# A change to a kernel

A Trainium2 kernel in Tile. Each change is traced through the code before it is run; then its result is given, and at the end why.

## The inputs

From the reference program:

~~~python
D_MODEL = 1024
BATCH = 1
SEQ = 1024
DEPTH = 1
DEC_BATCH = 1
DEC_SEQ = 256
PAST_LEN = 128
HEAD_DIM = 64
A_HEADS = 4
A_VDIM = 2 * HEAD_DIM
A_WIDTH = A_HEADS * A_VDIM
A_Q_COLS = A_HEADS * 2 * HEAD_DIM
A_K_COLS = A_HEADS * 2 * HEAD_DIM
A_V_COLS = A_HEADS * A_VDIM
B_HEADS = 8
B_KV_HEADS = 2
B_GROUP = B_HEADS // B_KV_HEADS
B_WIDTH = B_HEADS * HEAD_DIM
B_Q_COLS = B_HEADS * HEAD_DIM
B_K_COLS = B_KV_HEADS * HEAD_DIM
B_V_COLS = B_KV_HEADS * HEAD_DIM
MIX_WIDTH = A_WIDTH + B_WIDTH
IN_COLS = A_Q_COLS + A_K_COLS + A_V_COLS + B_Q_COLS + B_K_COLS + B_V_COLS
D_FF = 4 * D_MODEL
PLE_DIM = 256
GRID_W = 64
Q_BLOCK = 128
ROPE_THETA = 10000.0
ROPE_HALF = HEAD_DIM // 2
NORM_EPS = 1e-6
SUBLN_EPS = 1e-5
kernel_name = "hymba_diffattn_axialgqa_encoder"
_drawn_inputs = setup_inputs
def setup_inputs(seed: int = 0) -> dict:
    key = jax.random.key(seed)
    ks = jax.random.split(key, 24)
    f32 = jnp.float32
    def nrm(k, shape, scale):
        return jax.random.normal(k, shape, f32) * scale
    def gain(k, shape):
        return 1.0 + 0.02 * jax.random.normal(k, shape, f32)
    return {
        "x_prompt": nrm(ks[0], (BATCH, SEQ, D_MODEL), 1.0),
        "x_sample": nrm(ks[1], (DEC_BATCH, DEC_SEQ, D_MODEL), 1.0),
        "p_prompt": nrm(ks[2], (DEPTH, BATCH, SEQ, PLE_DIM), 1.0),
        "p_sample": nrm(ks[3], (DEPTH, DEC_BATCH, DEC_SEQ, PLE_DIM), 1.0),
        "w_in": nrm(ks[4], (DEPTH, D_MODEL, IN_COLS), D_MODEL ** -0.5),
        "g_mix": gain(ks[5], (DEPTH, D_MODEL)),
        "lambda_q1": nrm(ks[6], (DEPTH, HEAD_DIM), 0.1),
        "lambda_k1": nrm(ks[7], (DEPTH, HEAD_DIM), 0.1),
        "lambda_q2": nrm(ks[8], (DEPTH, HEAD_DIM), 0.1),
        "lambda_k2": nrm(ks[9], (DEPTH, HEAD_DIM), 0.1),
        "g_subln": gain(ks[10], (DEPTH, A_VDIM)),
        "g_qnorm": gain(ks[11], (DEPTH, HEAD_DIM)),
        "g_knorm": gain(ks[12], (DEPTH, HEAD_DIM)),
        "w_out": nrm(ks[13], (DEPTH, MIX_WIDTH, D_MODEL), MIX_WIDTH ** -0.5),
        "g_mlp": gain(ks[14], (DEPTH, D_MODEL)),
        "w_ff1": nrm(ks[15], (DEPTH, D_MODEL, D_FF), D_MODEL ** -0.5),
        "w_ff2": nrm(ks[16], (DEPTH, D_FF, D_MODEL), D_FF ** -0.5),
        "g_ple": gain(ks[17], (DEPTH, D_MODEL)),
        "w_ple_gate": nrm(ks[18], (DEPTH, D_MODEL, D_MODEL), D_MODEL ** -0.5),
        "w_ple_proj": nrm(ks[19], (DEPTH, PLE_DIM, D_MODEL), PLE_DIM ** -0.5),
        "g_final": gain(ks[20], (D_MODEL,)),
    }
def setup_inputs(seed=0):
    import zlib
    import numpy as np
    out = dict(_drawn_inputs(seed))
    spreads = {}
    factors = {'g_mix': 3.044,
     'lambda_q1': 4.076,
     'lambda_k2': 8.0,
     'g_subln': 4.835,
     'g_qnorm': 8.0,
     'g_knorm': 8.0,
     'g_mlp': 3.561,
     'g_ple': 8.0,
     'g_final': 2.942}
    for name, (base, spread) in spreads.items():
        noise = np.random.default_rng([zlib.crc32(name.encode()), seed]).standard_normal(out[name].shape)
        drawn = base * np.exp(spread * noise) if base else spread * noise
        out[name] = __import__('jax').numpy.asarray(drawn.astype(out[name].dtype))
    for name, factor in factors.items():
        out[name] = (out[name] * factor).astype(out[name].dtype)
    return out
~~~

## The kernel

This version passes the check below. Parts that the changes do not touch are left out, as marked.

~~~python
import collections
import contextlib
import functools
import itertools
from contextlib import ExitStack
import numpy as np
import concourse.bass as bass
import concourse.tile as tile
from concourse import mybir
from concourse.masks import make_identity
from concourse._compat import with_exitstack
F32 = mybir.dt.float32
# ... lines 13 to 18 left out
DRAM = bass.MemoryType.DRAM
P = 128
D = 1024
KD = D // P
# ... lines 23 to 26 left out
DFF = 4096
# ... lines 28 to 34 left out
def f(ap):
    return ap.bitcast(F32)
@with_exitstack
def encoder_kernel(ctx: ExitStack, tc: tile.TileContext, x, xT, pT, w_in, w_out, w_ff1, w_ff2, w_gate, w_proj,
                   g_mix, g_mlp, g_ple, g_subln, g_final, g_qn, g_kn, lams, rope, dist, y):
    nc = tc.nc
    pp2 = []
# ... lines 42 to 57 left out
    INPL = 8
    HNX = {9: 'W5'}
# ... lines 60 to 75 left out
    V, S, G, PE = nc.vector, nc.scalar, nc.gpsimd, nc.tensor
    dma = nc.sync.dma_start
    chain = []
    def load(*args):
        with tc.issue_after(chain[-1].ins) if chain else contextlib.nullcontext():
            chain[:] = [dma(*args)]
        return chain[0]
    def pool(name, bufs=1, side=None, space=None, stack=None):
        kw = dict(name=name, bufs=bufs, reuse_waits="tile")
        if side:
            kw["side"] = side
# ... lines 87 to 89 left out
    cp = pool("const", side="left")
    dp = ctx.enter_context(tc.tile_pool(name="dram", bufs=1, space=DRAM))
    qd = [dp.tile([2, P, T], F32, name=f"qd{i}") for i in range(8)]
    kd = [dp.tile([2, P, T], F32, name=f"kd{i}") for i in range(5)]
    vad = [dp.tile([T, 2, P], F32, name=f"vad{i}") for i in range(4)]
    vbd = [dp.tile([T, P], F32, name=f"vbd{i}") for i in range(2)]
    md = [dp.tile([P, 4, 2, T], F32, name=f"md{i}") for i in range(2)]
# ... lines 97 to 104 left out
    def col(name, src, n):
        t = cp.tile([P, n], F32, name=name)
        load(t, src)
# ... lines 108 to 110 left out
    gmlp = cp.tile([P, KD], F32, name="gmlp")
    neglam = cp.tile([P, 1], F32, name="neglam")
    def rsqrt(dst, src, scale, eps, tp, n, tag):
        vv = tp.tile([P, n], F32, tag=f"{tag}v", name=f"{tag}v")
        uu = tp.tile([P, n], F32, tag=f"{tag}u", name=f"{tag}u")
        V.tensor_scalar(vv, src, scale, eps, op0=ALU.mult, op1=ALU.add)
        S.activation(uu, vv, AF.Ln)
        S.activation(dst, uu, AF.Exp, scale=-0.5)
        if n == 1:
            S.activation(uu, dst, AF.Copy, scale=-0.5)
            V.scalar_tensor_tensor(vv, dst, dst, vv, op0=ALU.mult, op1=ALU.mult)
            V.scalar_tensor_tensor(dst, vv, -3.0, uu, op0=ALU.add, op1=ALU.mult)
            return
        V.tensor_tensor(uu, dst, dst, op=ALU.mult)
        V.tensor_tensor(uu, uu, vv, op=ALU.mult)
        V.tensor_scalar(uu, uu, -0.5, 1.5, op0=ALU.mult, op1=ALU.add)
        V.tensor_tensor(dst, dst, uu, op=ALU.mult)
    rstd1 = cp.tile([P, NT], F32, name="rstd1")
    def split3(ps, pairs, start=True, stop=True):
        n = len(pairs)
        for i, (a, b) in enumerate(pairs):
            PE.matmul(ps, a, b, start=start and i == 0, stop=stop and i == n - 1)
# ... lines 133 to 138 stand in the diff
        kn = 512 // n
        kw = {"bufs": WHB} if n == 256 else {}
        for kk in range(KD // kn):
            if kk in between:
                between[kk]()
            raw = rawp.tile([P, kn, n], F32, tag="raw", name=f"raw{tag}", bufs=RAWB if n == 256 else 2)
            w_dma[:] = [dma(raw, src[kk * kn * P:(kk + 1) * kn * P, c0:c0 + n].rearrange("(k p) c -> p k c", p=P))]
            a = wp.tile([P, kn, n], F32R, tag="wh", name=f"wh{tag}", **kw)
            b = wp.tile([P, kn, n], F32R, tag="wl", name=f"wl{tag}", **kw)
            S.activation(a, raw, AF.Copy)
            lo_eng.tensor_tensor(b, raw, f(a[:]), op=ALU.subtract)
# ... lines 150 to 153 left out
    def slot(tag, shape, dt, name):
        return slot_pool[tag].tile(shape, dt, tag=tag, name=name, bufs=1)
    def open_slots(pool_, tags):
        for tag in tags:
            slot_pool[tag] = pool_
            size = {"H": 2560, "L": 2560, "W": 1024, "Q": 1280, "T": 512}[tag[0]]
            slot(tag, [P, size], F32, tag)
    open_slots(pool("fz", side="left"), ["Q0", "Q1"])
    xs = ExitStack()
    xp = pool("xp", side="right", stack=xs)
    wp = pool("wp", side="right", bufs=WPB, stack=xs)
    rawp = pool("rawp", side="right", bufs=2, stack=xs)
    zp = pool("zp", side="right", bufs=2, stack=xs)
# ... lines 167 to 170 left out
    bp = pool("bp", side="left", bufs=2, stack=bs)
# ... lines 172 to 175 left out
    def weave(main, side, ratio, stop=False):
        owed = 0.0
        for c in main:
            owed += c * ratio
            while owed > 0 and side is not None:
                d = next(side, None)
                if d is None:
                    side = None
                    if stop:
                        return
                    break
                if d == 0.0:
                    break
                owed -= d
        if side is not None:
            drain(side)
    def drain(gen):
        for _ in gen:
            pass
    def mm_gen(ps, pairs, step=6):
        n = len(pairs)
        for i, (a, b) in enumerate(pairs):
            PE.matmul(ps, a, b, start=i == 0, stop=i == n - 1)
            if i % step == step - 1:
                yield step * ps.free_size() * 0.422
        if n % step:
            yield (n % step) * ps.free_size() * 0.422
    def load_x(t0, n, ks=KD, k1=0, kn=4, dma=dma, tag="xr"):
        for k0 in range(k1, k1 + ks, kn):
            xr = bp.tile([P, kn, n], F32, tag=tag, name="xr", bufs=2)
            dma(xr, xT[k0 * P:(k0 + kn) * P, t0:t0 + n].rearrange("(k p) t -> p k t", p=P))
            for k in range(k0, k0 + kn):
                S.activation(xh[:, k, t0:t0 + n], xr[:, k - k0], AF.Copy, scale=gmix[:, k:k + 1])
                V.scalar_tensor_tensor(xl[:, k, t0:t0 + n], xr[:, k - k0], gmix[:, k:k + 1], f(xh[:, k, t0:t0 + n]),
                                       op0=ALU.mult, op1=ALU.subtract)
    def stats_x(t0, n, dma=dma):
        for t in range(t0 // P, (t0 + n) // P):
            xt = bp.tile([P, D], F32, tag="xt", name="xt", bufs=2)
            dma(xt, x[t * P:(t + 1) * P, :])
            S.activation(xt, xt, AF.Square, accum_out=ss1[:, t:t + 1])
        t0, t1 = t0 // P, (t0 + n) // P
        rsqrt(rstd1[:, t0:t1], ss1[:, t0:t1], 1.0 / D, 1e-6, bp, t1 - t0, "r1")
# ... lines 218 to 224 left out
    ss1 = bp.tile([P, NT], F32, name="ss1", bufs=1)
    cs = bp.tile([P, 2, NT, 64], F32, name="cs", bufs=1)
    rc, rs = cs[:, 0], cs[:, 1]
    gq = bp.tile([P, 64], F32, name="gq", bufs=1)
    gk = bp.tile([P, 64], F32, name="gk", bufs=1)
    def norm_rope(ps, t, nh, g):
        r1 = rstd1[:, t:t + 1]
        sq = bp.tile([P, 4, 64], F32, tag="sq", name="sq")
        zg = bp.tile([P, 4, 64], F32, tag="zg", name="zg")
        ps3 = ps[:, :nh * 64].rearrange("p (h d) -> p h d", d=64)
        S.activation(sq[:, :nh], ps3, AF.Square, scale=r1)
        V.scalar_tensor_tensor(zg[:, :nh], ps3, r1, g[:, None, :].to_broadcast([P, nh, 64]),
                               op0=ALU.mult, op1=ALU.mult)
        ss = bp.tile([P, 4], F32, tag="ss", name="ss")
        V.tensor_reduce(out=ss[:, :nh], in_=sq[:, :nh], axis=AX.X, op=ALU.add)
        rr = bp.tile([P, 4], F32, tag="rr", name="rr")
        rsqrt(rr[:, :nh], ss[:, :nh], 1.0 / 64, 1e-6, bp, nh, f"rq{nh}")
        a = bp.tile([P, 4, 64], F32, tag="ra", name="ra")
        b = bp.tile([P, 4, 64], F32, tag="rb", name="rb")
        G.tensor_tensor(a[:, :nh], zg[:, :nh], rc[:, t:t + 1, :].to_broadcast([P, nh, 64]), op=ALU.mult)
# ... lines 245 to 250 left out
        G.tensor_tensor(a[:, :nh], a[:, :nh], b[:, :nh], op=ALU.add)
        o = bp.tile([P, 4, 64], F32, tag="ro", name="ro", bufs=3)
        V.tensor_tensor(o[:, :nh], a[:, :nh], rr[:, :nh, None].to_broadcast([P, nh, 64]), op=ALU.mult)
        return o.rearrange("p h d -> p (h d)")
    def b_unit(u, w, hook=None):
        kv = u == 2
        npair = 1 if kv else 2
        pend = collections.deque()
        pss = {}
        def finish(c0, cn, trp):
            for m in range(npair):
                hl = (bp.tile([P, 2, 512], F32R, tag="qkl", name="qkl", bufs=1) if kv
                      else bp.tile([P, 2, 512], F32R, tag="xr", name="qkl", bufs=2))
                S.activation(hl[:, 0, :cn], trp[m][:, :cn], AF.Copy)
                V.tensor_tensor(hl[:, 1, :cn], trp[m][:, :cn], f(hl[:, 0, :cn]), op=ALU.subtract)
                dst = kd[4] if kv else qd[4 + 2 * u + m]
                dma(dst[:, :, c0:c0 + cn].rearrange("v p t -> p v t"), f(hl[:, :, :cn]))
# ... lines 268 to 273 left out
        for (c0, cn) in TCH:
            trp = None
            for t in range(c0 // P, (c0 + cn) // P):
# ... lines 277 to 280 left out
                if kv and t == 0:
                    pss[1] = pp1.tile([P, 512], F32, tag="pb", name="psb", bufs=2)
                    for kq, u_ in itertools.product(range(4), range(2)):
                        split3((ps, pss[1])[u_][:, :256], tok_pairs(w, u_)[6 * kq:6 * kq + 6], kq == 0, kq == 3)
                        yield 1.0
                elif not kv or t != 1:
                    yield from mm_gen(ps[:, :256], tok_pairs(w, t))
                o = norm_rope(ps, t, 2 if kv else 4, gk if kv else gq)
                if kv:
                    hl = bp.tile([P, 2, 2, 64], F32R, tag="vbl", name="vbl")
                    vps = ps[:, 128:256].rearrange("p (h d) -> p h d", d=64)
                    r1 = rstd1[:, t:t + 1]
                    S.activation(hl[:, :, 0, :], vps, AF.Copy, scale=r1)
                    V.scalar_tensor_tensor(hl[:, :, 1, :], vps, r1, f(hl[:, :, 0, :]),
                                           op0=ALU.mult, op1=ALU.subtract)
                    for j in range(2):
                        dma(vbd[j][t * P:(t + 1) * P, :], f(hl[:, j].rearrange("p v d -> p (v d)")))
                if trp is None:
# ... lines 299 to 301 left out
                pend.append((o, t, c0, cn, trp))
        while pend:
            tr(pend.popleft())
    def va_unit(u, w):
        for t in range(NT):
            ps = pj("psv")
            yield from mm_gen(ps[:, :256], tok_pairs(w, t))
            hl = bp.tile([P, 2, 2, P], F32R, tag="vl", name="vl")
            v3 = ps[:, :256].rearrange("p (h d) -> p h d", d=P)
            r1 = rstd1[:, t:t + 1]
            S.activation(hl[:, :, 0, :], v3, AF.Copy, scale=r1)
            V.scalar_tensor_tensor(hl[:, :, 1, :], v3, r1, f(hl[:, :, 0, :]), op0=ALU.mult, op1=ALU.subtract)
            for j in range(2):
                dma(vad[2 * u + j][t * P:(t + 1) * P], f(hl[:, j]))
    def qk_unit(dst, scale, w):
        wh, wl = w
        for (c0, cn) in TCH:
# ... lines 319 to 322 left out
            yield from mm_gen(ps[:, :cn], pr, 3)
            hl = zp.tile([P, 2, 512], F32R, tag="zl", name="zl")
            z = f(hl[:, 1, :cn])
            V.scalar_tensor_tensor(z, ps[:, :cn], scale, R[:, c0:c0 + cn], op0=ALU.mult, op1=ALU.mult)
            S.activation(hl[:, 0, :cn], z, AF.Copy)
            G.tensor_tensor(hl[:, 1, :cn], z, f(hl[:, 0, :cn]), op=ALU.subtract)
            dma(dst[:, :, c0:c0 + cn].rearrange("v p t -> p v t"), f(hl[:, :, :cn]))
    def qk_a(h):
        for c, dst, sc in ((512 + P * h, kd[h], 1.0), (P * h, qd[h], -0.125 / SLOPES[h])):
            w = load_w(w_in, c, P, rawp, wp, "a", G, dma=load)
            yield from qk_unit(dst, sc, w)
    def wload(c, between={}, dma=dma):
        return load_w(w_in, c, 256, bp, bp, "p", V, between, dma)
    first_x = functools.partial(load_x, 0, 256, dma=load)
    w_kv = wload(2048, {1: lambda: first_x(4, 0, 2), 2: lambda: first_x(2, 4, 2, tag="xt"),
                        3: lambda: first_x(2, 6, 2, tag="xt")}, load)
    w_va0 = wload(1024, dma=load)
    stats_x(0, 256, load)
    load_x(256, 256, dma=load)
    load(gk, g_kn.to_broadcast([P, 64]))
    load(cs.rearrange("p a t d -> p (a t d)"), rope)
    stats_x(256, 256, load)
    load(gq, g_qn.to_broadcast([P, 64]))
    S.activation(gq, gq, AF.Copy, scale=0.125)
    def hook(t):
        if t in (0, 2, 4):
            load_x(512 + P * t, 256, dma=load)
            stats_x(512 + P * t, 256, load)
    gens = [b_unit(2, w_kv, hook), va_unit(0, w_va0)]
    for n in range(NT // 2):
        for g in gens:
            for _ in itertools.islice(g, 8):
                pass
    for g in gens:
        drain(g)
    w_b0, w_va1 = wload(1536, dma=load), wload(1280, dma=load)
    gple = col("gple", g_ple, KD)
    load(gmlp, g_mlp)
    gsub = col("gsub", g_subln, 1)
    S.activation(gsub, gsub, AF.Copy, scale=1.0 - LAM_INIT)
    lam_t = bp.tile([P, D], F32, tag="xt", name="lam_t", bufs=2)[:, :256].rearrange("p (a b) -> p a b", a=4)
    load(lam_t.rearrange("p a b -> p (a b)"), lams.to_broadcast([P, 256]))
    lam_p = bp.tile([P, 4, 64], F32, tag="sq", name="lam_p")[:, :2]
    V.tensor_tensor(lam_p, lam_t[:, 0::2, :], lam_t[:, 1::2, :], op=ALU.mult)
    lam_e = bp.tile([P, 2], F32, name="lam_e", bufs=1)
    V.tensor_reduce(out=lam_e, in_=lam_p, axis=AX.X, op=ALU.add)
    S.activation(lam_e, lam_e, AF.Exp)
    V.tensor_tensor(neglam, lam_e[:, 1:2], lam_e[:, 0:1], op=ALU.subtract)
    V.tensor_scalar(neglam, neglam, -LAM_INIT, None, op0=ALU.add)
    rp = pp1.tile([P, 512], F32, tag="pb", name="rp", bufs=2)
    PE.transpose(rp[:NT, :P], rstd1, ident)
    rr_t = bp.tile([P, 4, 64], F32, tag="sq", name="rr_t").rearrange("p h d -> p (h d)")[:NT, :P]
    S.activation(rr_t, rp[:NT, :P], AF.Copy)
# ... lines 376 to 383 stand in the diff
    ap = pool("ap", side="left", bufs=1, stack=ats)
    pp = pool("pp", space=PSUM, bufs=1, stack=ats)
    TILES = {
        "o": ([P, 256], F32, 3), "or": ([P, 256], F32, 1), "ml": ([P, 2, 256], F32R, 1),
        "mm": ([P, 2], F32, 4), "ll": ([P, 2], F32, 4), "rl": ([P, 2], F32, 4), "osq": ([P, 256], F32, 1),
        "kt": ([P, T], F32R, 3), f"vt{P}": ([P, NT, P], F32R, 1), "ph": ([P, 2, 256], F32R, PHB),
        "pl": ([P, 2, 256], F32R, PLB), "qt": ([P, 2, 2, 256], F32R, QTB), "p": ([P, 1024], F32, PB),
        "dist": ([P, DISTW], F16, 1), f"vt{2 * P}": ([P, NT, 2 * P], F32R, 1), "pq": ([P, 256], F32, 4),
    }
    MT = 0
    def tl(tag):
        shape, dt, bufs = TILES[tag]
# ... lines 396 to 403 left out
    def load_k(i, c):
        kt = slot("Q0", [P, T], F32R, "kt") if i == 4 and c == 0 else tl("kt")
# ... lines 406 to 408 left out
    def load_v(src):
        n = src.shape[1]
        vt = tl(f"vt{n}")
        dma(f(vt[:]), src.rearrange("(j p) e -> p j e", p=P))
        return vt
    def load_q(i, t0):
        qt = slot("Q1", [P, 2, 2, 256], F32R, "qt") if i == 4 and t0 == 0 else tl("qt")
# ... lines 416 to 427 left out
    rounds = collections.defaultdict(list)
    PH = {n: i for i, n in enumerate(("ld", "tr", "mx", "hi", "ex", "cb", "st", "lo", "qk", "fill", "av", "fin"))}
    def at(r, ph, fn):
        rounds[r].append((PH[ph], len(rounds[r]), fn))
    def mixed_out(r, ch, t0, get):
        st = {}
        def hi():
            st["hl"] = tl("ml")
            S.activation(st["hl"][:, 0], get(), AF.Copy)
        def lo():
            hl = st["hl"]
            G.tensor_tensor(hl[:, 1], get(), f(hl[:, 0]), op=ALU.subtract)
            dma(MD[ch][:, :, t0:t0 + 256], f(hl[:]))
# ... lines 441 to 443 left out
    def plan_unit(kind, idx, t0, c, b, shared):
# ... lines 445 to 448 left out
        st = {"ws": [None, None], "p": {}}
# ... lines 450 to 484 left out
        def mx(i, cc):
# ... lines 486 to 488 left out
            if is_a:
# ... lines 490 to 492 left out
                V.tensor_tensor_reduce(out=p[:, :sn], in0=ps[:, :sn], in1=dst_t[:, off:off + sn], scale=SLOPES[idx],
# ... lines 494 to 497 left out
        def ex(i, cc):
            p = st["p"][i, cc]
            if is_a:
                S.activation(p[:, :sn], p[:, :sn], AF.Exp, scale=-1.0, bias=st["m", i][:, cc:cc + 1],
                             accum_out=st["l", i][:, cc:cc + 1])
            else:
                S.activation(p[:, :sn], st["ps", i, cc][:, :sn], AF.Exp, scale=1.0, bias=st["m", i][:, 0:1],
                             accum_out=st["l", i][:, 0:1])
        def cb(i):
            rl, l = st["r", i], st["l", i]
            if is_a:
                p, p1 = st["p"][i, 0], st["p"][i, 1]
                V.reciprocal(rl, l)
                G.tensor_scalar(p[:, :sn], p[:, :sn], rl[:, 0:1], 1.0, op0=ALU.mult, op1=ALU.mult)
                V.tensor_scalar(rl[:, 1:2], rl[:, 1:2], neglam, None, op0=ALU.mult)
                V.scalar_tensor_tensor(p[:, :sn], p1[:, :sn], rl[:, 1:2], p[:, :sn], op0=ALU.mult, op1=ALU.add)
            else:
                V.reciprocal(rl[:, 0:1], l[:, 0:1])
                p = st["p"][i, c]
                G.tensor_scalar(p[:, :sn], p[:, :sn], rl[:, 0:1], 1.0, op0=ALU.mult, op1=ALU.mult)
            st["ws"][i] = p
# ... lines 519 to 524 left out
        def tr(j2):
            t = pp.tile([P, 2, 256], F32, tag="tr", name="tr", bufs=2)
            for jj in range(2):
                j = 2 * j2 + jj
                for i in range(2):
                    PE.transpose(t[:, jj, i * P:(i + 1) * P], st["ws"][i][:, j * P:(j + 1) * P], ident)
            st["tr", j2] = t
            return 436.0
        def hi(j2):
            ph = tl("ph")
            S.activation(ph, st["tr", j2], AF.Copy)
            st["ph", j2] = ph
        def lo(j2):
            pl = tl("pl")
            V.tensor_tensor(pl, st["tr", j2], f(st["ph", j2][:]), op=ALU.subtract)
            st["pl", j2] = pl
        def av(j2):
# ... lines 542 to 549 left out
            for n, (x_, y_) in enumerate(pr):
# ... lines 551 to 558 left out
        if is_a:
            def f1():
# ... lines 561 to 563 left out
                S.activation(o, st["av"][:, :256], AF.Copy, scale=gsub)
# ... lines 565 to 574 left out
            def f4():
                r, vv, o = st["or"], st["sq"], st["o"]
                G.tensor_tensor(vv, vv, r, op=ALU.mult)
                G.tensor_scalar(vv, vv, -0.5, 1.5, op0=ALU.mult, op1=ALU.add)
                G.tensor_tensor(r, r, vv, op=ALU.mult)
                G.tensor_tensor(o, o, r, op=ALU.mult)
# ... lines 581 to 585 left out
        else:
            def f1():
# ... lines 588 to 591 left out
                S.activation(tm[x_], st["av"][y_, :256], AF.Copy)
# ... lines 593 to 610 left out
    def qk_dma(n):
        raws = []
        for kk in range(2):
            raw = rawp.tile([P, 4, P], F32, tag="raw", name="rawq", bufs=2)
            c0 = qk_items[n][1]
            dma(raw, w_in[kk * 512:(kk + 1) * 512, c0:c0 + P].rearrange("(k p) c -> p k c", p=P))
            raws.append(raw)
        return raws
    def qk_split(raws):
        wh, wl = [], []
        for raw in raws:
            a = wp.tile([P, 4, P], F32R, tag="wh", name="whq")
            b = wp.tile([P, 4, P], F32R, tag="wl", name="wlq")
            S.activation(a, raw, AF.Copy)
            G.tensor_tensor(b, raw, f(a[:]), op=ALU.subtract)
# ... lines 626 to 629 left out
    def qk_rest():
        w = qk_split(qk_dma(0))
        for n, (h, col, dst, sc) in enumerate(qk_items):
            more = n + 1 < len(qk_items)
            raws = qk_dma(n + 1) if more else None
            wh, wl = w
            for ci, (c0, cn) in enumerate(TCH):
# ... lines 637 to 640 left out
                yield from mm_gen(ps[:, :cn], pr, 3)
                def evac(ps=ps, c0=c0, cn=cn, dst=dst, sc=sc, eng=V if LV and not more and ci == 2 else G):
                    hl = zp.tile([P, 2, 512], F32R, tag="zl", name="zl")
                    z = f(hl[:, 1, :cn])
                    V.scalar_tensor_tensor(z, ps[:, :cn], sc, R[:, c0:c0 + cn], op0=ALU.mult, op1=ALU.mult)
                    S.activation(hl[:, 0, :cn], z, AF.Copy)
                    eng.tensor_tensor(hl[:, 1, :cn], z, f(hl[:, 0, :cn]), op=ALU.subtract)
                    dma(dst[:, :, c0:c0 + cn].rearrange("v p t -> p v t"), f(hl[:, :, :cn]))
                deferred.append(evac)
                yield 0.0
                if ci == 0 and more:
                    w = qk_split(raws)
                elif ci == 0:
                    op_state["w0"] = opw_dma(0, "Q1")
            qk_done.append(n)
    op_state = {}
    def open_out_proj():
        xs.close()
        fr = pool("fr", side="right")
        open_slots(fr, [f"H{i}" for i in range(7)] + [f"W{i}" for i in range(9)])
        op_state["h"] = [slot(f"H{j}", [P, 2560], F32, "h_sb") for j in range(NT // 2)]
    TORD = (0, 1, 2, 3, 8, 9, 4, 5, 6, 7)
# ... lines 663 to 665 left out
    RO = 1
# ... lines 667 to 669 left out
    def opw_dma(ch, tag=None):
        if tag:
            t = slot(tag, [P, D], F32, "wor")
            raws = [t[:, i * 512:i * 512 + 512] for i in range(2)]
        else:
            n = next(raw_n) % 2
            raws = [op_state["h"][2 * n + i + RO][:, 2 * D:] for i in range(2)]
        for i in range(2):
            dma(raws[i], w_out[ch * P:(ch + 1) * P, i * 512:i * 512 + 512])
        return raws
    def opw_split(raws):
        n = next(ow_n) % 5
        if n < 2:
            w = slot(f"H{5 + n}", [P, 2, D], F32R, "ow")
            a, b = w[:, 0], w[:, 1]
        else:
            a, b = (slot(f"W{2 * n - 4 + i}", [P, D], F32R, "ow")[:] for i in range(2))
        for i, raw in enumerate(raws):
            c = slice(i * 512, i * 512 + 512)
            S.activation(a[:, c], raw, AF.Copy)
            G.tensor_tensor(b[:, c], raw, f(a[:, c]), op=ALU.subtract)
        return a, b
    def out_proj(chs, ws, ahead, banks, first):
        mts = {}
        def load_mt(it):
            t = TORD[it]
            mt = mts[it] = slot(("W6", "W7", "W8")[it % 3 if first or it < 6 else it % 2], [P, 4, 2, P], F32R, "mt")
            d = dma(f(mt[:]), md[0 if first else 1][:, :, :, t * P:(t + 1) * P])
            if first:
                with tc.issue_after(d.ins):
                    for t_ in TORD[it + XA if it else 0:it + 1 + XA]:
                        dma(h_row(t_), x[t_ * P:(t_ + 1) * P])
        if first:
            raws = [op_state.pop("w0"), opw_dma(chs[1]), opw_dma(chs[2])]
            for n in range(4):
                for _ in range(Y[n > 0]):
                    yield 0.0
                ws.append(opw_split(raws.pop(0)))
                if n == 0:
                    raws.append(opw_dma(chs[3], "Q1"))
                    load_mt(0)
        else:
            raws = []
            for n, ch in enumerate(chs):
                if n >= len(ws):
                    raws.append(opw_dma(ch))
                    if len(raws) == 2:
                        yield 0.0
                        yield 0.0
                        ws.append(opw_split(raws.pop(0)))
            while raws:
                ws.append(opw_split(raws.pop(0)))
        nb = 0
        for it, t in enumerate(TORD):
            while any((ch, t // 2 * 256) not in md_done for ch in chs):
                yield 0.0
# ... lines 726 to 728 left out
            if it == 0:
                for _ in range(Y[2]):
                    yield 0.0
            for n0 in range(0, D, 512):
# ... lines 733 to 735 left out
                for i in range(4):
                    mh, ml = (mt[:, i, v, :] for v in range(2))
                    a, b = (w[:, n0:n0 + 512] for w in ws[i])
                    pr += [(mh, a), (mh, b), (ml, a)]
                yield from mm_gen(ps, pr, 3)
# ... lines 741 to 743 left out
                deferred.append(evac)
                yield 0.0
            if not first:
                op_done.append(t)
            if ahead and it in (2, 5):
                ahead.pop(0)()
    w_next = []
    op_done = []
    def side_work():
        yield from qk_rest()
        flush()
        open_out_proj()
        chs2 = (2, 3, 6, 7)
        ahead = []
        for ch in chs2[:2]:
            box = []
# ... lines 760 to 765 stand in the diff
    norm_ends = []
    scales = []
    def behind_norm(fn):
        with tc.issue_after(norm_ends[0].ins), tc.issue_after(norm_ends[1].ins):
            return fn()
    def mlp_norm(t):
        pos = TORD.index(t)
        j, half = divmod(pos, 2)
        h = h_row(t)
        dma(hd[half][:, j], h)
        st = cp.tile([P, 5], F32, tag=f"nst{half}", name="nst", bufs=1)
        s0, s1, u, v, rs = (st[:, i:i + 1] for i in range(5))
        early = pos < INPL
        hn[t] = (h if early else slot(HNX[pos], [P, D], F32, "hn") if pos in HNX else
                 ntp.tile([P, D], F32, tag="hn", name="hn", bufs=1))
        for n, s in enumerate((s0, s1)):
            c = slice(n * 512, n * 512 + 512)
            junk = (op_state["h"][j][:, 2 * D:] if pos < 6 else
                    ntp.tile([P, D], F32, tag="hn", name="hj", bufs=1)[:, c] if early else hn[t][:, c])
            sq = S.activation(junk, h[:, c], AF.Square, accum_out=s)
        V.tensor_scalar(v, s0, 1.0 / D, 1e-6, op0=ALU.mult, op1=ALU.add)
        S.activation(u, s1, AF.Ln, scale=1.0 / D, bias=v)
        V.scalar_tensor_tensor(v, s1, 1.0 / D, v, op0=ALU.mult, op1=ALU.add)
        ends = [S.activation(rs, u, AF.Exp, scale=-0.5)]
        V.scalar_tensor_tensor(v, rs, rs, v, op0=ALU.mult, op1=ALU.mult)
        V.tensor_scalar(v, v, -0.5, 1.5, op0=ALU.mult, op1=ALU.add)
        with tc.issue_after(sq.ins):
            while scales:
                scales.pop()()
        if early:
            V.tensor_tensor(rs, rs, v, op=ALU.mult)
            scales.append(lambda: S.activation(h, h, AF.Copy, scale=rs))
        else:
            ends.append(V.tensor_scalar(hn[t], h, rs, v, op0=ALU.mult, op1=ALU.mult))
        norm_ends[:] = ends
    normed = 0
    def norms():
        nonlocal normed
        while normed < len(op_done):
            mlp_norm(op_done[normed])
            normed += 1
    banks2 = [pj]
    side = side_work()
    dma(dst_t, dist)
    owed = PRE
    while owed > 0:
        d = next(side)
        flush()
        owed -= d
    owed = 0.0
    last = max(rounds)
    for r in range(min(rounds), last + 1):
        cost = 0.0
        todo = sorted(rounds[r], key=lambda q: q[:2])
        for ph, _, fn in todo:
            if ph < PH["fill"]:
                cost += fn() or 0.0
        flush()
        lead = sum((fn_ph == PH["av"]) * LC for fn_ph, _, _ in todo)
# ... lines 825 to 830 stand in the diff
                break
            owed -= d
        for ph, _, fn in todo:
            if ph >= PH["fill"]:
                fn()
    flush()
    ats.close()
    HT = T // 2
    HP = NT // 2
    HC = HCP * P
    HS = (slice(0, HC), slice(HC, HT))
    pp2.append(pool("pp2", space=PSUM, bufs=1))
    bank = lambda tag, name: pj(name) if tag == "pj" else pp2[0].tile([P, 512], F32, tag=tag, name=name, bufs=2)
    banks2.append(lambda name: bank("f2", name))
    open_slots(pool("flz", side="left"), ["W9", "T2"])
    open_slots(pool("fl", side="left"), [f"L{i}" for i in range(1, 8)])
    HSLOT = {1: 0, 6: 1, 7: 2, 5: 3, 4: 5, 2: 6, 3: 4}
    open_slots(pool("fw", side="left"), ["W10", "W11"])
    LO = {i: slot(f"L{i}", [P, 4, HT], F32R, f"nlo{i}") for i in range(1, 8)}
    HI = {}
    nts = ExitStack()
    ntp = pool("ntp", side="left", stack=nts)
    NP1 = DFF // 256
    NB = NP1 // 2
# ... lines 855 to 861 stand in the diff
        w1raw.setdefault(p, []).append(raw)
    quarter = {}
    def mlp_transpose(pos):
        j, half = divmod(pos, 2)
        src = hn.pop(TORD[pos])
        for kh in range(2):
            tr = pp2[0].tile([P, 4, P], F32, tag="f1" if pos % 2 and pos < TRP else "tr", name="trn", bufs=2)
            for k in range(4):
                PE.transpose(tr[:, k], src[:, (kh * 4 + k) * P:(kh * 4 + k + 1) * P], ident)
            if j in NBX and kh == 0:
                if half == 0:
                    quarter[j] = slot("W2", [P, 2, 4, P], F32, "nb")
                b = quarter[j][:, half]
            else:
                b = ntp.tile([P, 4, P], F32, tag="nb", name="nb", bufs=NBB)
            quarter[j, kh, half] = b
            S.activation(b, tr, AF.Copy)
            yield 436.0
        if half and j < HP - 1:
            for i, b in mlp_sums(j):
                if j >= DIRECT.get(i, HP):
                    n_split(i, slice(j * P, (j + 1) * P), V, b)
                else:
                    G.dma_start(f(LO[i][:, :, j * P:(j + 1) * P]), b)
    DIRECT = {1: 1, 6: 2, 7: 3, 4: 3, 5: 3}
    nt_n = itertools.count()
    def mlp_sums(j):
        b11, b21, b12, b22 = (quarter.pop((j, kh, half)) for half in range(2) for kh in range(2))
        def sum_(x, y, op, n):
            if n < 2 or j == HP - 1:
                b = (ntp.tile([P, 4, P], F32, tag="nt", name="nt", bufs=1) if next(nt_n) % 2 else
                     slot("T2", [P, 4, P], F32, "nt"))
# ... lines 894 to 897 left out
        yield 1, b11
        t3 = sum_(b22, b12, ALU.subtract, 0)
        t2 = sum_(t3, b11, ALU.add, 1)
        yield 6, t2
        yield 7, t3
        yield 4, sum_(b21, t2, ALU.subtract, 2)
        yield 5, sum_(b12, b11, ALU.subtract, 3)
        yield 2, b21
        yield 3, b22
    def transposes():
# ... lines 908 to 920 stand in the diff
            S.activation(h, src, AF.Copy)
            eng.tensor_tensor(l, src, f(h), op=ALU.subtract)
# ... lines 923 to 945 stand in the diff
    def n_split(i, c, lo_eng, src=None):
        if src is None:
            src = f(LO[i][:, :, c])
        if i not in HI:
            HI[i] = slot(f"H{HSLOT[i]}", [P, 4, HT], F32R, f"nhi{i}")
# ... lines 951 to 971 stand in the diff
            steps += 1
        if ahead and ahead[0][0] <= steps:
            ahead.pop(0)[1]()
    flush()
    norms()
    drain(trs)
    for _, fn in ahead:
        fn()
    slots = itertools.cycle(("f1", "pj", "f2", "tr"))
    q_n = itertools.count()
    class Unit1:
# ... lines 983 to 986 left out
        def put(self, i):
            tag = next(slots)
            wh, wl = WN[self.p][i]
            pss = []
            for h in self.halves:
# ... lines 992 to 996 left out
                pss.append(bank(tag, "f1_")[:, :c.stop - c.start])
# ... lines 998 to 1000 left out
        def evac(self, i, h, ps):
            c = HS[h]
            def q(n):
                if n not in self.q:
                    t = slot(f"Q{next(q_n) % 3}", [P, 2, HT], F32, "q")
                    for x, m in enumerate((1, 6) if n in (1, 6) else (7, 5)):
                        self.q[m] = t[:, x]
                return self.q[n][:, c]
            def out(n, fi, th):
                if fi == th:
                    V.scalar_tensor_tensor(q(n), q(n), 0.0, q(n), op0=ALU.max, op1=ALU.mult)
                else:
                    S.activation(q(n), q(n), AF.Relu)
                    S.activation(q(n), q(n), AF.Square)
                if h == 1 and n != 6:
                    keep(n, self.q[n])
            def keep(n, t):
                dma(ad[{1: 1, 7: 2, 5: 4}.get(n, n)][self.p // 2][self.p % 2], t)
            if i == 1:
                S.activation(q(1), ps, AF.Copy)
            elif i == 6:
                V.tensor_tensor(q(6), ps, q(1), op=ALU.add)
            elif i == 7:
                V.tensor_tensor(q(7), ps, q(6), op=ALU.add)
            elif i == 5:
# ... lines 1026 to 1028 left out
            elif i == 4:
                V.tensor_tensor(q(7), ps, q(7), op=ALU.add)
                out(7, 1, 0)
            elif i == 2:
                V.tensor_tensor(q(1), ps, q(1), op=ALU.add)
                out(1, 0, 0)
            elif i == 3:
# ... lines 1036 to 1039 left out
        def sums(self):
            def keep(i, t):
                dma(ad[i][self.p // 2][self.p % 2], t)
            a11, a21, a12, a22 = (self.q[n] for n in (1, 6, 7, 5))
            s = slot("Q3", [P, 2, HT], F32, "qs")
            s3, s2 = s[:, 0], s[:, 1]
            V.tensor_tensor(s3, a11, a21, op=ALU.subtract)
            keep(7, s3)
            V.tensor_tensor(s2, a22, s3, op=ALU.subtract)
            keep(6, s2)
            V.tensor_tensor(a21, a21, a22, op=ALU.add)
            keep(5, a21)
# ... lines 1052 to 1060 stand in the diff
        n_split(i, slice(HT - P, HT), V, b)
    nts.close()
# ... lines 1063 to 1070 stand in the diff
    OPS = {}
# ... lines 1072 to 1078 stand in the diff
    def load2(m):
        n, b = divmod(m, NB)
        i = O2[n]
        t = AR[m] = slot(ARS[m % 2], [P, 2, HT], F32, "ar")
        dma(t, ad[i][b].rearrange("c p t -> p c t"))
        WR[m] = []
        for x, y in WSRC[i]:
            if i == 1:
                t = kt2[b] = slot(KTS[b], [P, 2, 512], F32, "kt2")
            else:
                t = slot(WRS[next(wr_n) % 6], [P, 2, 512], F32, "w2r")
                WR[m].append(t[:])
            dma(t, w2v[b, x][:, :, y * 512:y * 512 + 512])
    def prep(m):
# ... lines 1093 to 1095 left out
        if i in (7, 5):
            V.tensor_tensor(r[0], r[0], r[1], op=ALU.subtract)
        w = k if i in (1, 6, 4) else r[0]
        ao = slot(AOS[m % 3], [P, 2, 2, HT], F32R, "ao")
        wo = slot(WOS[m % 3], [P, 2, 2, 512], F32R, "wo")
        OPS[m] = ao[:, 0], ao[:, 1], wo[:, 0], wo[:, 1]
        S.activation(ao[:, 0], a, AF.Copy)
        S.activation(wo[:, 0], w, AF.Copy)
        V.tensor_tensor(ao[:, 1], a, f(ao[:, 0]), op=ALU.subtract)
        V.tensor_tensor(wo[:, 1], w, f(wo[:, 0]), op=ALU.subtract)
        if i == 7:
            G.tensor_tensor(k, r[0], k, op=ALU.add)
        elif i == 6:
            G.tensor_tensor(k, r[0], k, op=ALU.subtract)
# ... lines 1110 to 1114 left out
    def load_h(half, n, tag):
        t = hq[half, n] = slot(tag, [P, HP, 512], F32, "hq")
# ... lines 1117 to 1120 left out
    def put2(m):
        n, b = divmod(m, NB)
        ah, al, bh, bl = OPS.pop(m)
        if b == 0:
            if O2[n] in (1, 7):
                acc[O2[n]] = slot({1: "H5", 7: "L4"}[O2[n]], [P, HP, 512], F32, "acc")
            banks_of[n] = [bank(tag, "f2_") for tag in BANKS[n].split()]
# ... lines 1128 to 1135 left out
    def evac2(i, j, ps):
# ... lines 1137 to 1139 left out
        if i == 1:
            S.activation(u, ps, AF.Copy)
            add(G, h_of(j, 0, 0), u)
        elif i == 7:
            S.activation(v, ps, AF.Copy)
        elif i == 6:
            add(V, u, ps)
            add(V, v, u)
            add(G, h_of(j, 0, 1), u)
            add(G, h_of(j, 1, 0), v)
            add(V, h_of(j, 1, 1), v)
        elif i == 5:
            V.tensor_tensor(h_of(j, 1, 1), ps, h_of(j, 1, 1), op=ALU.add)
            V.tensor_tensor(h_of(j, 0, 1), ps, h_of(j, 0, 1), op=ALU.add)
        else:
# ... lines 1155 to 1170 stand in the diff
                elif i == 6:
                    load2(1)
                elif i == 7:
                    prep(0)
                elif i == 4:
                    prep(1)
                elif i == 3:
                    prep(2)
    FORD = [TORD[2 * j + h] for h in (1, 0) for j in range(HP)]
    gw, pw, n3 = [], [], {}
    g_n = itertools.count()
    def w_raw(src):
        n = next(g_n)
        t = slot("W10" if n < 4 else f"W{8 + n % 2}", [P, D], F32, "graw")
        dma(t, src)
        return t
    def gate_w(k, tags):
        raw = w_raw(w_gate[k * P:(k + 1) * P, :])
        if len(tags) == 1:
            t = slot(tags[0], [P, 2, D], F32R, "gw")
            a, b = t[:, 0], t[:, 1]
        else:
            a, b = (slot(t, [P, D], F32R, "gw")[:] for t in tags)
        S.activation(a, raw, AF.Copy, scale=gple[:, k:k + 1])
        V.scalar_tensor_tensor(b, raw, gple[:, k:k + 1], f(a), op0=ALU.mult, op1=ALU.subtract)
        gw.append((a, b))
    def proj_w(k, tag):
        raw = w_raw(w_proj[k * P:(k + 1) * P, :])
        t = slot(tag, [P, 2, D], F32R, "pw")
        S.activation(t[:, 0], raw, AF.Copy)
        V.tensor_tensor(t[:, 1], raw, f(t[:, 0]), op=ALU.subtract)
        pw.append((t[:, 0], t[:, 1]))
# ... lines 1203 to 1206 left out
    def gate_input(t):
        n3_ = slot(("H5", "L4")[next(gi_n) % 2], [P, 2, KD, P], F32R, "n3")
        n3h, n3l = n3_[:, 0], n3_[:, 1]
        for n in range(2):
            tr = pp2[0].tile([P, 4, P], F32, tag="tr", name="trg", bufs=2)
            for k in range(4):
                PE.transpose(tr[:, k], h_half(t, n)[:, k * P:(k + 1) * P], ident)
            S.activation(n3h[:, 4 * n:4 * n + 4], tr, AF.Copy)
            V.tensor_tensor(n3l[:, 4 * n:4 * n + 4], tr, f(n3h[:, 4 * n:4 * n + 4]), op=ALU.subtract)
# ... lines 1216 to 1222 left out
        S.activation(rn, rn, AF.Copy, scale=-1.0)
        return n3h, n3l, rn
    QUADS = {2: (0, 0, "H6"), 3: (0, 1, "L2"), 4: (1, 0, "H4"), 5: (1, 1, "L3")}
    for m in range(NM):
# ... lines 1227 to 1231 left out
        if m >= 4 * NB and m % 4 == 0 and len(gw) < 4:
            gate_w(len(gw), KTS[2 * len(gw):2 * len(gw) + 2])
        if m == NM - 4:
            fqs.close()
            gq_ = pool("gq", side="left", bufs=2)
            for k in range(2):
                gate_w(4 + k, (ARS[k],))
        elif m == NM - 3:
# ... lines 1240 to 1242 left out
        elif m == NM - 2:
# ... lines 1244 to 1246 left out
    gfin = slot(AOS[(NM - 1) % 3], [P, D], F32, "gfin")
    dma(gfin, g_final.to_broadcast([P, D]))
    for ti, t in enumerate(FORD):
# ... lines 1250 to 1258 left out
        S.activation(p_h, pr_, AF.Copy)
        G.tensor_tensor(p_l, pr_, f(p_h[:]), op=ALU.subtract)
# ... lines 1261 to 1263 left out
        if last:
            banks[0].append(pj("psg"))
            banks[1].append(bank("tr", "psp"))
        ends = []
        def gate(i):
# ... lines 1269 to 1274 left out
            for m, (a, b) in enumerate(pr):
# ... lines 1276 to 1278 left out
            S.activation(e, ps, AF.Exp, scale=rn)
            V.tensor_scalar(d, e, 1e18, 1.0, op0=ALU.min, op1=ALU.add)
            S.activation(e, d, AF.Ln)
            S.activation(e, e, AF.Exp, scale=-1.0)
            (V if late else G).tensor_tensor(d, d, e, op=ALU.mult)
# ... lines 1284 to 1294 left out
        def add(i, e, pq):
# ... lines 1296 to 1299 left out
            (V if late else G).tensor_tensor(h, h, e, op=ALU.subtract)
            S.activation(e, h, AF.Square, accum_out=ss[:, i:i + 1])
        if last:
            es = [gate(i) for i in range(3)]
            with tc.issue_after(ends[0].ins):
# ... lines 1305 to 1319 left out
        if last:
            for (n0, nn), e in zip(pieces[1:], es[1:]):
                S.activation(h_half(t, 1)[:, n0 - 512:n0 - 512 + nn], e, AF.Copy, scale=rf)
# ... lines 1323 to 1328 left out
def _rope_tables():
# ... lines 1330 to 1333 left out
        fr = np.float32(10000.0) ** (-np.arange(0, 32, 2).astype(np.float32) / np.float32(32))
        fr = fr.astype(np.float32)
        return r[:, None] * fr, c[:, None] * fr
    cs, sn = [], []
    for s in (NP_TOK, NS_TOK):
        ar, ac = angles(s)
        cs.append(np.concatenate([np.cos(ar), np.cos(ar), np.cos(ac), np.cos(ac)], 1))
        sn.append(np.concatenate([-np.sin(ar), np.sin(ar), -np.sin(ac), np.sin(ac)], 1))
    return np.concatenate(cs).astype(np.float32), np.concatenate(sn).astype(np.float32)
def kernel(x_prompt, x_sample, p_prompt, p_sample, w_in, g_mix, lambda_q1, lambda_k1, lambda_q2, lambda_k2, g_subln,
           g_qnorm, g_knorm, w_out, g_mlp, w_ff1, w_ff2, g_ple, w_ple_gate, w_ple_proj, g_final):
# ... lines 1345 to 1365 left out
    args = [nc.dram_tensor(f"in_{n}", a.shape, mybir.dt.from_np(a.dtype), kind="ExternalInput").ap()
# ... lines 1367 to 1373 left out
~~~

## The check

Each version is built for the chip and then run in the instruction-level simulator with its race detector on. The run must end, and the outputs must be finite and agree with the reference within bounds. A version can fail by a data race, a semaphore race, a deadlock, NaN or inf, wrong values, a read of memory that it has not written, or a refusal by the build. The simulator fills memory that was never written with NaN and refuses most reads of bytes that still belong to an earlier tile. Tile gives a tile its slot at its first write; tiles of one tag take their slots in the order in which the code first writes them, while other ready work may be reordered; a deadlock over slots is found when the kernel is built.

## Change 1, to the kernel above

~~~diff
--- before.py
+++ after.py
@@ -133,6 +133,8 @@
     w_dma = []
     WHB = 11
     RAWB = 6
+    EVERY = 4
+    FETCH = ((5, 7), (6, 2), (7, 5), (8, 4))
     def load_w(src, cols, n, rawp, wp, tag, lo_eng, between={}, dma=dma):
         c0 = cols
         hi, lo = [], []
@@ -376,8 +378,47 @@
     rd = dp.tile([1, T], F32, name="rd")
     dma(rd.rearrange("a (t p) -> (a t) p", p=P), rr_t)
     dma(R, rd.to_broadcast([P, T]))
-    weave(b_unit(0, w_b0), va_unit(1, w_va1), 1.0)
-    weave(b_unit(1, wload(1792, dma=load)), qk_a(0), 1.0)
+    NEW = 2
+    wed = {(p, i): dp.tile([P, 2, 4, P], F32, name=f"wed{p}_{i}") for p in range(NEW) for i in range(1, 8)}
+    def early_w1():
+        for p in range(NEW):
+            raws = []
+            for kh in range(2):
+                raw = slot(f"Q{kh}", [P, 4, 256], F32, "w1e")
+                dma(raw, w_ff1[kh * 512:kh * 512 + 512, p * 256:(p + 1) * 256].rearrange("(k p) c -> p k c", p=P))
+                for k in range(4):
+                    S.activation(raw[:, k], raw[:, k], AF.Copy, scale=gmlp[:, 4 * kh + k:4 * kh + k + 1])
+                raws.append(raw)
+            a11, a12, a21, a22 = (raws[x][:, :, c * P:c * P + P] for c in range(2) for x in range(2))
+            yield
+            def out(i, src):
+                hl = bp.tile([P, 2, 4, P], F32R, tag="xt", name="w1o", bufs=2)
+                S.activation(hl[:, 0], src, AF.Copy)
+                V.tensor_tensor(hl[:, 1], src, f(hl[:, 0]), op=ALU.subtract)
+                dma(wed[p, i], f(hl[:]))
+            out(1, a11)
+            t = bp.tile([P, 2, 4, P], F32, tag="qkl", name="w1t", bufs=1)
+            s3, s2 = t[:, 0], t[:, 1]
+            G.tensor_tensor(s3, a11, a21, op=ALU.subtract)
+            G.tensor_tensor(s2, a22, s3, op=ALU.subtract)
+            yield
+            for i, src in ((6, s2), (7, s3), (2, a12)):
+                out(i, src)
+                yield
+            G.tensor_tensor(s3, a12, s2, op=ALU.subtract)
+            G.tensor_tensor(s2, a21, a22, op=ALU.add)
+            for i, src in ((5, s2), (4, a22), (3, s3)):
+                out(i, src)
+                yield
+    def along(main, side, every):
+        for n, c in enumerate(main):
+            yield c
+            if n % every == every - 1:
+                next(side, None)
+    early = early_w1()
+    weave(along(b_unit(0, w_b0), early, EVERY), va_unit(1, w_va1), 1.0)
+    weave(along(b_unit(1, wload(1792, dma=load)), early, EVERY), qk_a(0), 1.0)
+    drain(early)
     bs.close()
     ats = ExitStack()
     late = pool("late", side="left", bufs=1, stack=ats)
@@ -760,6 +801,12 @@
             ahead.append(lambda ch=ch: w_next.append(opw_split(opw_dma(ch))))
         yield from out_proj((0, 1, 4, 5), [], ahead, [pj], True)
         yield from out_proj(chs2, w_next, None, banks2, False)
+    WN = collections.defaultdict(dict)
+    EARLY = ({1: 3, 6: 2, 7: 9, 2: 10, 5: 11, 4: 8, 3: 4}, {1: 0, 6: 6, 7: 7, 5: 3, 4: 1, 2: 4, 3: 5})
+    def w1_fetch(p, i):
+        hl = slot(f"W{EARLY[p][i]}", [P, 2, 4, P], F32R, "w1")
+        dma(f(hl[:]), wed[p, i])
+        WN[p][i] = hl[:, 0], hl[:, 1]
     hd = [dp.tile([P, NT // 2, D], F32, name=f"hd{i}") for i in range(2)]
     hn = {}
     ntp = None
@@ -825,6 +872,9 @@
         owed += max((cost + lead) * (0.0 if r <= 6 else RATIO if r < LATE else RATIO2), LEAD.get(r, 0.0))
         while owed > 0:
             d = next(side, None)
+            if op_done and not WN[0]:
+                w1_fetch(0, 1)
+                w1_fetch(0, 6)
             norms()
             if not d:
                 owed = 0.0
@@ -855,7 +905,7 @@
     ad = {i: [dp.tile([2, P, HT], F32, name=f"ad{i}_{b}") for b in range(NB)] for i in range(1, 8)}
     w1_n = itertools.count()
     def w1_load(p, kh):
-        raw = slot(("W8", "W9", "W10", "W11")[next(w1_n) % 4], [P, 4, 256], F32, "w1r")
+        raw = slot(("W9", "W10", "W11", "W8")[next(w1_n) % 4], [P, 4, 256], F32, "w1r")
         dma(raw, w_ff1[kh * 512:kh * 512 + 512, p * 256:(p + 1) * 256].rearrange("(k p) c -> p k c", p=P))
         for k in range(4):
             G.tensor_scalar(raw[:, k], raw[:, k], gmlp[:, 4 * kh + k:4 * kh + k + 1], 1.0, op0=ALU.mult, op1=ALU.mult)
@@ -908,13 +958,11 @@
         for pos in range(NT):
             yield from mlp_transpose(pos)
     O1 = (1, 6, 7, 2, 5, 4, 3)
-    WSLOT = {1: 3, 6: 6, 7: 7, 5: 0, 4: 1, 2: 4, 3: 5}
-    WN = {}
+    WSLOT = {1: 0, 6: 6, 7: 7, 5: 3, 4: 1, 2: 4, 3: 5}
     def w1_ops(p):
         r0, r1 = w1raw.pop(p)
         a11, a12, a21, a22 = r0[:, :, 0:P], r1[:, :, 0:P], r0[:, :, P:], r1[:, :, P:]
-        ws = WN[p] = {}
-        GS = G if p > 1 else V
+        ws = WN[p]
         def split(i, src, eng=V):
             hl = slot(f"W{WSLOT[i]}", [P, 2, 4, P], F32R, "w1")
             h, l = ws[i] = hl[:, 0], hl[:, 1]
@@ -923,23 +971,23 @@
         split(1, a11)
         t = slot("W2", [P, 2, 4, P], F32, "w1s")
         s3, s2 = t[:, 0], t[:, 1]
-        GS.tensor_tensor(s3, a11, a21, op=ALU.subtract)
-        GS.tensor_tensor(s2, a22, s3, op=ALU.subtract)
+        G.tensor_tensor(s3, a11, a21, op=ALU.subtract)
+        G.tensor_tensor(s2, a22, s3, op=ALU.subtract)
         yield
         split(6, s2)
         yield
         split(7, s3)
         yield
-        split(2, a12, GS)
+        split(2, a12, G)
         yield
-        GS.tensor_tensor(s3, a12, s2, op=ALU.subtract)
-        GS.tensor_tensor(s2, a21, a22, op=ALU.add)
+        G.tensor_tensor(s3, a12, s2, op=ALU.subtract)
+        G.tensor_tensor(s2, a21, a22, op=ALU.add)
         split(5, s2)
         yield
-        split(4, a22, GS)
+        split(4, a22, G)
         yield
         split(3, s3)
-        if 0 < p < NP1 - 2:
+        if p < NP1 - 2:
             for kh in range(2):
                 w1_load(p + 2, kh)
         yield
@@ -951,21 +999,16 @@
         splits[:] = (S.activation(HI[i][:, :, c], src, AF.Copy),
                      lo_eng.tensor_tensor(LO[i][:, :, c], src, f(HI[i][:, :, c]), op=ALU.subtract))
     splits = []
-    trs, steps, ops0 = transposes(), 0, None
+    trs, steps = transposes(), 0
     w1raw = {}
     def first(i):
         n_split(i, slice(0, min(HC, DIRECT.get(i, HP) * P)), V)
     ahead = [(n, lambda i=i: first(i)) for i, n in FIRST]
     for n, c in enumerate(side):
         flush()
-        if len(op_done) >= 6 and ops0 is None:
-            for kh in range(2):
-                w1_load(0, kh)
-            ops0 = w1_ops(0)
-            next(ops0)
-        if len(op_done) >= 8 and 1 not in w1raw:
-            for kh in range(2):
-                w1_load(1, kh)
+        for m, i in FETCH:
+            if len(op_done) >= m and i not in WN[0]:
+                w1_fetch(0, i)
         norms()
         if c and n % 2 and steps < 2 * (len(op_done) - TLAG):
             next(trs)
@@ -1052,9 +1095,9 @@
             V.tensor_tensor(s3, a12, s2, op=ALU.subtract)
             keep(3, s3)
     units = [Unit1(0, (0,)), Unit1(0, (1,))] + [Unit1(p, (0, 1)) for p in range(1, NP1)]
-    for _ in range(2):
-        next(ops0)
-    behind_norm(lambda: drain(ops0))
+    w1_fetch(0, 3)
+    for i in O1[:3]:
+        w1_fetch(1, i)
     for i in O1[3:]:
         behind_norm(lambda: first(i))
     for i, b in mlp_sums(HP - 1):
@@ -1063,8 +1106,6 @@
     fqs = ExitStack()
     fq = pool("fq", side="left", stack=fqs)
     open_slots(fq, ["Q2", "Q3"])
-    for kh in range(2):
-        w1_load(2, kh)
     n2 = [lambda i=i: n_split(i, slice(HC, HT - P), V) if DIRECT.get(i, HP) > 3 else None for i in O1]
     O2 = (1, 7, 6, 4, 5, 3, 2)
     NM = NB * len(O2)
@@ -1072,7 +1113,7 @@
     AR, WR, acc = {}, {}, {}
     AOS, WOS, ARS, WRS = ("H0", "H2", "H3"), ("H1", "L7", "L5"), ("L1", "L6"), ("W8", "W9", "Q0", "Q1", "Q2", "Q3")
     WSRC = {1: ((0, 0),), 7: ((1, 1), (0, 1)), 6: ((1, 0),), 4: (), 5: ((0, 1), (0, 0)), 3: ((1, 1),), 2: ((1, 0),)}
-    KTS = ("W3", "W6", "W7", "W0", "W1", "W4", "W5", "W2")
+    KTS = ("W0", "W6", "W7", "W3", "W1", "W4", "W5", "W2")
     kt2 = {}
     wr_n = itertools.count()
     w2v = w_ff2.rearrange("(b c x r) n -> b x r c n", c=2, x=2, r=P)
@@ -1155,16 +1196,20 @@
             h = h_of(j, *{4: (1, 0), 3: (0, 1), 2: (0, 0)}[i])
             V.tensor_tensor(h, ps, h, op=ALU.add)
     for n, u in enumerate(units):
-        ops = w1_ops(u.p + 1) if n and u.p + 1 < NP1 else None
+        ops = w1_ops(u.p + 1) if n > 1 and u.p + 1 < NP1 else None
         for i in O1:
             if n == 0:
                 n2.pop(0)()
             u.put(i)
-            if ops and n == 1:
-                with tc.issue_after(splits[0].ins), tc.issue_after(splits[1].ins):
-                    next(ops, None)
-            elif ops:
+            if ops:
                 next(ops, None)
+            elif n == 1:
+                if i in (5, 4, 3):
+                    w1_fetch(1, {5: 5, 4: 4, 3: 3}[i])
+                if i == 3:
+                    w1_fetch(1, 2)
+                if i in (7, 2, 5, 4):
+                    w1_load(2 if i in (7, 2) else 3, i in (2, 4))
             if u.p == NP1 - 1:
                 if i == 1:
                     load2(0)
~~~

### Trace

1. Hunks in order.
 - Constants `EVERY`, `FETCH`.
 - DRAM tiles `wed`; `early_w1` works in Q0/Q1 and in the `bp` tags `xt` and `qkl`; `along` interleaves it with two `b_unit` runs.
 - `WN` becomes a defaultdict; `EARLY` and `w1_fetch` fill W slots by DMA.
 - The round loop fetches (0,1) and (0,6).
 - `w1_load` rotates W9, W10, W11, W8.
 - `WSLOT` swaps W0 and W3; `GS` becomes `G`; the reload condition is now `p < NP1 - 2`.
 - `ops0` goes; `FETCH` replaces it; (0,3) and three weights of p=1 are fetched after the side work.
 - The `w1_load(2, kh)` pair goes; `KTS` swaps W0 and W3.
 - Unit n=1 fetches the rest of p=1 and loads raws 2 and 3.

2. Do the shapes of `early_w1` fit? `w1e` is [P, 4, 256] = 1024 floats in a slot of 1280. `w1o` is 1024 floats under `xt`, whose largest tiles are [P, D]. `w1t` is 1024 floats under `qkl`, which the kv unit wrote as [P, 2, 512]. Slots opened with size 1024 take [P, 2, 4, P] exactly. No SBUF growth is added.

3. Who writes `gmlp` before the in-place scaling? `load(gmlp, g_mlp)` stands before the weave. The kv unit, the only other `qkl` user, is drained before it. `lam_t` on `xt` has its last read, the `lam_p` multiply, earlier in the code. Both tags therefore have releasable predecessors.

4. Is the algebra the same? The comprehension runs c outside and x inside: (x0,c0), (x1,c0), (x0,c1), (x1,c1). `w1_ops` assigns `r0[:, :, 0:P], r1[:, :, 0:P], r0[:, :, P:], r1[:, :, P:]`, the same order. s3 = a11 − a21, s2 = a22 − s3, then s3 = a12 − s2 and s2 = a21 + a22, and outputs 5, 4, 3 take s2, a22, s3, as in `w1_ops`. The yields before the rewrite of s2 follow `out(6, s2)` and `out(7, s3)`, so their reads precede the rewrite in the code. G, V and ACT touch only SBUF here.

5. Does the second trip, p=1, wait on itself? Its Q0 and Q1 tiles need the last reads of p=0 raws: a12 by the subtraction, a21/a22 by the add and `out(4, a22)`. All precede p=1 in the generator. `drain(early)` runs before `bs.close()`, so every `wed` tile has its write traced before any fetch. The later `kt` in Q0 and `qt` in Q1 follow in code order.

6. Are W3 and W2 free when the round loop fetches? `opw_split` uses n%5: calls 0–3 give H5, H6, W0/W1, W2/W3; calls 4–7 give W4/W5, H5, H6, W0/W1. The second projection never uses W2 or W3. `op_done` grows only with `not first`, so the first projection's matmuls on W2/W3 are already traced.

7. Remaining p=0 slots: W9, W10, W11 are opened before the `FETCH` loop. W8 holds `mt` for it=2 and it=5 in the second pass (`it % 3 if first or it < 6 else it % 2`), and is fetched at 8 done tokens. W4 is fetched after the side loop, when all its matmuls are traced. Between them (0,1) and (0,6) from the round loop, the four of `FETCH` and (0,3) make seven weights. If no token finished before the rounds end, 1 and 6 would be missing; the round loop's `norms()` call suggests tokens finish there, but the pacing constants are not printed.

8. Is W2 used by anything else while it holds weight 6 of p=0? Yes: `if j in NBX and kh == 0` writes `quarter[j] = slot("W2", ...)` in `mlp_transpose`, traced after the round-loop fetch. That tile could be placed only after both p=0 units read weight 6. The second of these needs the last token block, which needs all transposes. Any j in `NBX` would hence make a cycle. The value of `NBX` is in a left-out line; an empty one makes the branch dead. The former code put `w1s` in W2 from 6 done tokens on, whose readers did not need the transposes, so it does not settle the value. This stays open.

9. p=1 slots: W0 (second projection's last weights), W6 and W7 (`mt`) are fetched after the side work. W5 held `hn` at pos 9, read by the transposes, and is fetched at i=3 of n=1. W3 is fetched at i=5, after weight 1's last read at i=1. W1 is free at i=4. W4 takes weight 2 after `u.put(3)`, the last read of (0,3). Every fetch follows the last read that frees its slot.

10. Raw loads at n=1: i=7 → `w1_load(2, False)` in W9, which held weight 7, just read; i=2 → kh=True in W10, weight 2; i=5 → raw 3 in W11, weight 5; i=4 → W8, weight 4. `True` acts as 1 in the index arithmetic. All four reuse a slot just after its reader.

11. Steady state: n=2 is p=1 and runs `w1_ops(2)`; its split i follows `u.put(i)` of p=1, and `EARLY[1]` equals `WSLOT`. Its `w1s` in W2 follows weight 6 of p=0. Its end loads p=4 into W9, W10, where raw 2 has been read. p=13 loads 15; p=14 and 15 load none.

12. Last unit: `load2(0)` at i=1 writes `KTS[0]` = W0, the slot of weight 1 just read; `load2(1)` at i=6 writes W6. The `KTS` swap matches `WSLOT`. Raw 15 lies in W11 and W8 and is read in unit p=14, before the W8 of `WRS` is taken.

13. Removed ordering: `issue_after(splits[...])` and the `behind_norm` around `ops0` only paced work that no longer exists there. DMA reads of `wed` depend on tracked writes of tiles, so semaphores still follow the data.

14. Weighing: values, shapes and reuse order close. The one cycle needs a non-empty `NBX`, which the printed lines do not establish. The riskiest new access is the early fetch of weight 6 into W2; that fetch itself is closed by the n%5 slot walk. The forecast is a pass, with a slot deadlock as the main alternative.

Verdict before the run: it passes the check (chance of passing: 62 in 100).

### Result

The version deadlocked.

~~~text
DeadlockException: Deadlock detected!
Tile w1_10578 (needed by I-10579, InstDMACopy from kernel.py::808) is waiting for a slot of tag 'W3' of pool 'fr' (bufs=1); all of that tag's slots are held by w1_9214.
Tile w1r_10555 (needed by I-10556, InstDMACopy from kernel.py::909) is waiting for a slot of tag 'W10' of pool 'fw' (bufs=1); all of that tag's slots are held by w1_10010.
Tile w1r_10580 (needed by I-10581, InstDMACopy from kernel.py::909) is waiting for a slot of tag 'W11' of pool 'fw' (bufs=1); all of that tag's slots are held by w1_10085.
Tile nb_9931 (needed by I-9932, InstActivation from kernel.py::928) is waiting for a slot of tag 'W2' of pool 'fr' (bufs=1); all of that tag's slots are held by w1_9216.
Tile w1r_10605 (needed by I-10606, InstDMACopy from kernel.py::909) is waiting for a slot of tag 'W8' of pool 'fr' (bufs=1); all of that tag's slots are held by w1_10145.
Tile w1r_10533 (needed by I-10534, InstDMACopy from kernel.py::909) is waiting for a slot of tag 'W9' of pool 'flz' (bufs=1); all of that tag's slots are held by w1_9946.
Tile trn_10195 (needed by I-10196, InstMatmult from kernel.py::920) is waiting for a slot of tag 'tr' of pool 'pp2' (bufs=2); all of that tag's slots are held by trn_10179, trn_9926.
Tile nb_10184 (needed by I-10185, InstActivation from kernel.py::928) is waiting for a slot of tag 'nb' (without tag= or offset=, a tile's tag is its name) of pool 'ntp' (bufs=6); all of that tag's slots are held by nb_10046, nb_10062, nb_10109, nb_10122, nb_9968, nb_9992.
Tile w1_10636 (needed by I-10637, InstDMACopy from kernel.py::808) is waiting for a slot of tag 'W5' of pool 'fr' (bufs=1); all of that tag's slots are held by hn_10276.
Tile w1_10638 (needed by I-10639, InstDMACopy from kernel.py::808) is waiting for a slot of tag 'W4' of pool 'fr' (bufs=1); all of that tag's slots are held by w1_10334.
[cut]
~~~

## Trying a fix

Step 8 already found this fault. `nb_9931` waits for 'W2', held by `w1_9216`, the second round-loop fetch, weight 6 of p=0; `NBX` is therefore not empty. The printed W3 to W11 waits follow from that cycle; the list is cut. The weight needs a slot that no transpose uses: W6, after the last `mt`, with (1,6) fetched behind its readers.

~~~diff
--- before.py
+++ after.py
@@ -803,5 +803,5 @@
         yield from out_proj(chs2, w_next, None, banks2, False)
     WN = collections.defaultdict(dict)
-    EARLY = ({1: 3, 6: 2, 7: 9, 2: 10, 5: 11, 4: 8, 3: 4}, {1: 0, 6: 6, 7: 7, 5: 3, 4: 1, 2: 4, 3: 5})
+    EARLY = ({1: 3, 6: 6, 7: 9, 2: 10, 5: 11, 4: 8, 3: 4}, {1: 0, 6: 6, 7: 7, 5: 3, 4: 1, 2: 4, 3: 5})
     def w1_fetch(p, i):
         hl = slot(f"W{EARLY[p][i]}", [P, 2, 4, P], F32R, "w1")
@@ -875,5 +875,4 @@
             if op_done and not WN[0]:
                 w1_fetch(0, 1)
-                w1_fetch(0, 6)
             norms()
             if not d:
@@ -1096,6 +1095,7 @@
             keep(3, s3)
     units = [Unit1(0, (0,)), Unit1(0, (1,))] + [Unit1(p, (0, 1)) for p in range(1, NP1)]
+    w1_fetch(0, 6)
     w1_fetch(0, 3)
-    for i in O1[:3]:
+    for i in (1, 7):
         w1_fetch(1, i)
     for i in O1[3:]:
@@ -1205,6 +1205,6 @@
                 next(ops, None)
             elif n == 1:
-                if i in (5, 4, 3):
-                    w1_fetch(1, {5: 5, 4: 4, 3: 3}[i])
+                if i in (6, 5, 4, 3):
+                    w1_fetch(1, i)
                 if i == 3:
                     w1_fetch(1, 2)
~~~

W2 now carries the `quarter` tiles and only later `w1s`, so no p=0 weight stands before the transposes. W6 passes from `mt` to (0,6), then to (1,6) after unit 1 has put weight 6, then to the p=2 split. No space is added, and each p still gets seven weights. The main risk is a second fault in the early fetches, or a race in the simulator, which the failing build never reached. A pass is more likely than not. Chance of passing: 77 in 100.

The patched version passed the check.

The run confirms that W2 no longer closes a cycle and that the later fetches fit. It does not test them alone, and the patched version was not run on a chip. The patch cures the fault and keeps the change. It gives up fetching weight 6 of p=0 beside the rounds, and delays weight 6 of p=1 until unit 1 has put its predecessor. No printed line shows another place to mend.

## Why change 1 failed

The rule is from the slot model stated under "The check" and the code: a tag with `bufs=1` gives its slot to the next tile only after the last use of the earlier one, and tiles take it in code order.

In the kernel before the change, weight 6 of p=0 went to W6. Its `w1s` entered W2 only from 6 finished tokens on, likely behind the `nb` tiles that `NBX` selects.

On a chip. The build stops while the instructions are being ordered, so no program exists and nothing reaches a chip.

The trace in hindsight. Step 8 described the cycle, then left it open on the value of `NBX`, and step 14 forecast a pass. The printed branch was evidence against an empty `NBX`: `if j in NBX and kh == 0`, with a W2 slot, a `quarter[j]` dictionary and a half index, looks like working code, and any j in it suffices.

Step 8 also wrongly said that the readers of the former `w1s` did not need the transposes. Its last reader, `split(3, s3)`, wrote W5, which by `HNX` held the `hn` of pos 9 until the transposes had read it.

Step 14 called the W2 fetch "closed by the n%5 slot walk". That walk covers only earlier users of W2; the later user was the danger.

Step 6's slot walk, step 7's count of seven weights and step 12's raw slots recount correctly. The patched version keeps all three apart from the move of weight 6, which joins W6 behind the `mt` tiles.

To carry over. When a change moves a long-lived tile into a single-buffer slot earlier, list the tiles later written to that tag and ask whether the new tile's last reader depends on any of them. A printed branch that uses the tag counts as a user unless a line shows it dead.
